# Reordering of the x and B transposes and their evacuations in the SSD mixer, with the order chosen per head group

A Trainium2 kernel in raw Bass, reviewed for correctness before it was run.

## The reference

~~~python
import math
import jax, jax.numpy as jnp
from jax import lax
import numpy as np
D_MODEL = 1024
BATCH = 1
SEQ = 256
DEPTH = 2
DEC_BATCH = 8
DEC_SEQ = 16
PAST_LEN = 512
CHUNK = 64
N_A = max(1, DEPTH // 2)
N_B = DEPTH - N_A
EPS = 1e-6
D_FF = 2816
PLE_DIM = 256
SSM_EXPAND = 2
D_INNER = SSM_EXPAND * D_MODEL
SSM_HEAD_DIM = 64
SSM_HEADS = D_INNER // SSM_HEAD_DIM
SSM_GROUPS = 4
SSM_HPG = SSM_HEADS // SSM_GROUPS
D_STATE = 128
CONV_W = 4
GN = SSM_GROUPS * D_STATE
CONV_DIM = D_INNER + 2 * GN
IN_A = D_INNER + CONV_DIM + SSM_HEADS
SSD_CHUNK = CHUNK
MLA_HEADS = 16
Q_LORA = 512
KV_LORA = 256
QK_NOPE = 64
QK_ROPE = 32
V_HEAD = 64
ROPE_BASE = 10000.0
ATTN_SCALE = (QK_NOPE + QK_ROPE) ** -0.5
Q_BLOCK = 128
kernel_name = 'yoco_ssd_mla_macaron_stream_step'
def rmsnorm(x, g):
    xf = x.astype(jnp.float32)
    y = xf * lax.rsqrt(jnp.mean(xf * xf, axis=-1, keepdims=True) + EPS)
    return (y * g.astype(jnp.float32)).astype(x.dtype)
def swiglu(u, wg, wu, wd):
    return (jax.nn.silu(u @ wg) * (u @ wu)) @ wd
def rope(x, pos):
    half = QK_ROPE // 2
    inv = ROPE_BASE ** (-jnp.arange(half, dtype=jnp.float32) / half)
    ang = pos.astype(jnp.float32)[:, None] * inv[None, :]
    shape = (pos.shape[0],) + (1,) * (x.ndim - 3) + (half,)
    cos = jnp.cos(ang).reshape(shape)
    sin = jnp.sin(ang).reshape(shape)
    xf = x.astype(jnp.float32)
    x1, x2 = xf[..., :half], xf[..., half:]
    return jnp.concatenate([x1 * cos - x2 * sin, x1 * sin + x2 * cos], axis=-1).astype(x.dtype)
def causal_conv(u, buf, w, b):
    T = u.shape[1]
    up = jnp.concatenate([buf.astype(u.dtype), u], axis=1)
    y = b + sum(up[:, k:k + T] * w[k] for k in range(CONV_W))
    return y, up[:, -(CONV_W - 1):]
def ssd_scan(x, dt, A, Bm, Cm, s0):
    b, T = x.shape[0], x.shape[1]
    L = min(SSD_CHUNK, T)
    nc = T // L
    f32 = jnp.float32
    xdt = (x.astype(f32) * dt[..., None]).reshape(b, nc, L, SSM_GROUPS, SSM_HPG, SSM_HEAD_DIM)
    a = (dt * A).reshape(b, nc, L, SSM_GROUPS, SSM_HPG)
    Bc = Bm.astype(f32).reshape(b, nc, L, SSM_GROUPS, D_STATE)
    Cc = Cm.astype(f32).reshape(b, nc, L, SSM_GROUPS, D_STATE)
    causal = jnp.tril(jnp.ones((L, L), dtype=bool))
    def step(s, inp):
        xk, ak, bk, ck = inp
        acs = jnp.cumsum(ak, axis=1)
        at = jnp.moveaxis(acs, 1, -1)
        seg = jnp.exp(jnp.where(causal, at[..., :, None] - at[..., None, :], -jnp.inf))
        cb = jnp.einsum('blgn,bsgn->bgls', ck, bk)
        y_diag = jnp.einsum('bghls,bsghp->blghp', cb[:, :, None] * seg, xk)
        y_off = jnp.einsum('blgn,bghpn->blghp', ck, s) * jnp.exp(acs)[..., None]
        to_end = jnp.exp(acs[:, -1:] - acs)
        s_new = s * jnp.exp(acs[:, -1])[..., None, None] + jnp.einsum('blgn,blghp->bghpn', bk, xk * to_end[..., None])
        return s_new, y_diag + y_off
    sw = lambda t: jnp.swapaxes(t, 0, 1)
    s_init = s0.astype(f32).reshape(b, SSM_GROUPS, SSM_HPG, SSM_HEAD_DIM, D_STATE)
    s_fin, y = lax.scan(step, s_init, (sw(xdt), sw(a), sw(Bc), sw(Cc)))
    y = sw(y).reshape(b, T, SSM_HEADS, SSM_HEAD_DIM)
    return y, s_fin.reshape(b, SSM_HEADS, SSM_HEAD_DIM, D_STATE)
def mamba2_mixer(u, conv_buf, ssm_state, w_in, conv_w, conv_b, dt_bias, A_log, Dp, norm_g, w_out):
    b, T, _ = u.shape
    zxbcdt = u @ w_in
    z = zxbcdt[..., :D_INNER]
    xbc = zxbcdt[..., D_INNER:D_INNER + CONV_DIM]
    dt_raw = zxbcdt[..., D_INNER + CONV_DIM:]
    xbc, new_buf = causal_conv(xbc, conv_buf, conv_w, conv_b)
    xbc = jax.nn.silu(xbc)
    xs = xbc[..., :D_INNER].reshape(b, T, SSM_HEADS, SSM_HEAD_DIM)
    Bm = xbc[..., D_INNER:D_INNER + GN].reshape(b, T, SSM_GROUPS, D_STATE)
    Cm = xbc[..., D_INNER + GN:].reshape(b, T, SSM_GROUPS, D_STATE)
    dt = jax.nn.softplus(dt_raw.astype(jnp.float32) + dt_bias.astype(jnp.float32))
    A = -jnp.exp(A_log.astype(jnp.float32))
    y, s_new = ssd_scan(xs, dt, A, Bm, Cm, ssm_state)
    y = y + Dp.astype(jnp.float32)[:, None] * xs.astype(jnp.float32)
    y = y.reshape(b, T, D_INNER).astype(u.dtype)
    y = rmsnorm(y * jax.nn.silu(z), norm_g)
    return y @ w_out, new_buf, s_new
def mla_kv_side(h, pos, ln_kv, w_kv_a, kv_norm, kr_norm):
    kv = rmsnorm(h, ln_kv) @ w_kv_a
    c_kv = rmsnorm(kv[..., :KV_LORA], kv_norm)
    k_rope = rope(rmsnorm(kv[..., KV_LORA:], kr_norm), pos)
    return c_kv, k_rope
def mla_expand(c_kv, w_kv_b, k_norm):
    b, S, _ = c_kv.shape
    kvb = (c_kv @ w_kv_b).reshape(b, S, MLA_HEADS, QK_NOPE + V_HEAD)
    k_nope = rmsnorm(kvb[..., :QK_NOPE], k_norm)
    return k_nope, kvb[..., QK_NOPE:]
def mla_queries(u, pos, w_dq, q_norm, w_q_b, qn_nope, qn_rope):
    b, T, _ = u.shape
    cq = rmsnorm(u @ w_dq, q_norm)
    q = (cq @ w_q_b).reshape(b, T, MLA_HEADS, QK_NOPE + QK_ROPE)
    q_nope = rmsnorm(q[..., :QK_NOPE], qn_nope)
    q_rope = rope(rmsnorm(q[..., QK_NOPE:], qn_rope), pos)
    return q_nope, q_rope
def attend(q_nope, q_rope, k_nope, k_rope, v, q_pos, k_pos):
    s = (jnp.einsum('bqhd,bkhd->bhqk', q_nope, k_nope)
         + jnp.einsum('bqhr,bkr->bhqk', q_rope, k_rope)).astype(jnp.float32) * ATTN_SCALE
    mask = (k_pos // CHUNK)[None, :] <= (q_pos // CHUNK)[:, None]
    s = jnp.where(mask[None, None], s, -jnp.inf)
    p = jax.nn.softmax(s, axis=-1).astype(v.dtype)
    return jnp.einsum('bhqk,bkhd->bqhd', p, v)
def attend_blocked(q_nope, q_rope, k_nope, k_rope, v, pos):
    b, T = q_nope.shape[0], q_nope.shape[1]
    nb = T // Q_BLOCK
    qn = jnp.swapaxes(q_nope.reshape(b, nb, Q_BLOCK, MLA_HEADS, QK_NOPE), 0, 1)
    qr = jnp.swapaxes(q_rope.reshape(b, nb, Q_BLOCK, MLA_HEADS, QK_ROPE), 0, 1)
    qp = pos.reshape(nb, Q_BLOCK)
    out = lax.map(lambda a: attend(a[0], a[1], k_nope, k_rope, v, a[2], pos), (qn, qr, qp))
    return jnp.swapaxes(out, 0, 1).reshape(b, T, MLA_HEADS, V_HEAD)
def setup_inputs(seed: int = 0) -> dict:
    key = jax.random.key(seed)
    ks = iter(jax.random.split(key, 64))
    f32 = jnp.float32
    def nrm(shape, fan_in):
        return jax.random.normal(next(ks), shape, f32) * fan_in ** -0.5
    def gain(shape):
        return 1.0 + 0.05 * jax.random.normal(next(ks), shape, f32)
    x_prompt = jax.random.normal(next(ks), (BATCH, SEQ, D_MODEL), f32)
    x_sample = jax.random.normal(next(ks), (DEC_BATCH, DEC_SEQ, D_MODEL), f32)
    p_prompt = jax.random.normal(next(ks), (DEPTH, BATCH, SEQ, PLE_DIM), f32)
    p_sample = jax.random.normal(next(ks), (DEPTH, DEC_BATCH, DEC_SEQ, PLE_DIM), f32)
    state_conv = jax.random.normal(next(ks), (N_A, DEC_BATCH, CONV_W - 1, CONV_DIM), f32)
    state_ssm = 0.1 * jax.random.normal(next(ks), (N_A, DEC_BATCH, SSM_HEADS, SSM_HEAD_DIM, D_STATE), f32)
    cache_kv_latent = jax.random.normal(next(ks), (DEC_BATCH, PAST_LEN, KV_LORA), f32)
    cache_k_rope = jax.random.normal(next(ks), (DEC_BATCH, PAST_LEN, QK_ROPE), f32)
    ln_ffn1 = gain((DEPTH, D_MODEL))
    w1_gate = nrm((DEPTH, D_MODEL, D_FF), D_MODEL)
    w1_up = nrm((DEPTH, D_MODEL, D_FF), D_MODEL)
    w1_down = nrm((DEPTH, D_FF, D_MODEL), D_FF)
    ln_mix = gain((DEPTH, D_MODEL))
    ln_ffn2 = gain((DEPTH, D_MODEL))
    w2_gate = nrm((DEPTH, D_MODEL, D_FF), D_MODEL)
    w2_up = nrm((DEPTH, D_MODEL, D_FF), D_MODEL)
    w2_down = nrm((DEPTH, D_FF, D_MODEL), D_FF)
    ln_ple = gain((DEPTH, D_MODEL))
    w_ple_in = nrm((DEPTH, PLE_DIM, D_MODEL), PLE_DIM)
    w_ple_gate = nrm((DEPTH, D_MODEL, D_MODEL), D_MODEL)
    a_in_proj = nrm((N_A, D_MODEL, IN_A), D_MODEL)
    a_conv_w = nrm((N_A, CONV_W, CONV_DIM), CONV_W)
    a_conv_b = 0.01 * jax.random.normal(next(ks), (N_A, CONV_DIM), f32)
    dt0 = jnp.exp(jax.random.uniform(next(ks), (N_A, SSM_HEADS), f32, math.log(1e-3), math.log(1e-1)))
    a_dt_bias = dt0 + jnp.log(-jnp.expm1(-dt0))
    a_A_log = jnp.log(jax.random.uniform(next(ks), (N_A, SSM_HEADS), f32, 1.0, 16.0))
    a_D = 1.0 + 0.1 * jax.random.normal(next(ks), (N_A, SSM_HEADS), f32)
    a_norm = gain((N_A, D_INNER))
    a_out_proj = nrm((N_A, D_INNER, D_MODEL), D_INNER)
    ln_kv = gain((D_MODEL,))
    w_kv_a = nrm((D_MODEL, KV_LORA + QK_ROPE), D_MODEL)
    kv_norm = gain((KV_LORA,))
    kr_norm = gain((QK_ROPE,))
    w_kv_b = nrm((KV_LORA, MLA_HEADS * (QK_NOPE + V_HEAD)), KV_LORA)
    k_norm = gain((QK_NOPE,))
    b_w_dq = nrm((N_B, D_MODEL, Q_LORA), D_MODEL)
    b_q_norm = gain((N_B, Q_LORA))
    b_w_q_b = nrm((N_B, Q_LORA, MLA_HEADS * (QK_NOPE + QK_ROPE)), Q_LORA)
    b_qn_nope = gain((N_B, QK_NOPE))
    b_qn_rope = gain((N_B, QK_ROPE))
    b_w_o = nrm((N_B, MLA_HEADS * V_HEAD, D_MODEL), MLA_HEADS * V_HEAD)
    return {'x_prompt': x_prompt, 'x_sample': x_sample, 'p_prompt': p_prompt, 'p_sample': p_sample,
            'state_conv': state_conv, 'state_ssm': state_ssm,
            'cache_kv_latent': cache_kv_latent, 'cache_k_rope': cache_k_rope,
            'ln_ffn1': ln_ffn1, 'w1_gate': w1_gate, 'w1_up': w1_up, 'w1_down': w1_down,
            'ln_mix': ln_mix, 'ln_ffn2': ln_ffn2, 'w2_gate': w2_gate, 'w2_up': w2_up, 'w2_down': w2_down,
            'ln_ple': ln_ple, 'w_ple_in': w_ple_in, 'w_ple_gate': w_ple_gate,
            'a_in_proj': a_in_proj, 'a_conv_w': a_conv_w, 'a_conv_b': a_conv_b, 'a_dt_bias': a_dt_bias,
            'a_A_log': a_A_log, 'a_D': a_D, 'a_norm': a_norm, 'a_out_proj': a_out_proj,
            'ln_kv': ln_kv, 'w_kv_a': w_kv_a, 'kv_norm': kv_norm, 'kr_norm': kr_norm,
            'w_kv_b': w_kv_b, 'k_norm': k_norm,
            'b_w_dq': b_w_dq, 'b_q_norm': b_q_norm, 'b_w_q_b': b_w_q_b,
            'b_qn_nope': b_qn_nope, 'b_qn_rope': b_qn_rope, 'b_w_o': b_w_o}
def reference(x_prompt, x_sample, p_prompt, p_sample, state_conv, state_ssm, cache_kv_latent, cache_k_rope,
              ln_ffn1, w1_gate, w1_up, w1_down, ln_mix, ln_ffn2, w2_gate, w2_up, w2_down,
              ln_ple, w_ple_in, w_ple_gate,
              a_in_proj, a_conv_w, a_conv_b, a_dt_bias, a_A_log, a_D, a_norm, a_out_proj,
              ln_kv, w_kv_a, kv_norm, kr_norm, w_kv_b, k_norm,
              b_w_dq, b_q_norm, b_w_q_b, b_qn_nope, b_qn_rope, b_w_o):
    def run_group(x, p, pos, conv_in, ssm_in, past_ckv, past_kr):
        b, T = x.shape[0], x.shape[1]
        h = x
        convs, ssms = [], []
        ckv_new = kr_new = k_nope = v = k_rope_all = k_pos = None
        for i in range(DEPTH):
            h = h + 0.5 * swiglu(rmsnorm(h, ln_ffn1[i]), w1_gate[i], w1_up[i], w1_down[i])
            u = rmsnorm(h, ln_mix[i])
            if i < N_A:
                mix, cbuf, sst = mamba2_mixer(u, conv_in[i], ssm_in[i], a_in_proj[i], a_conv_w[i], a_conv_b[i],
                                              a_dt_bias[i], a_A_log[i], a_D[i], a_norm[i], a_out_proj[i])
                convs.append(cbuf)
                ssms.append(sst)
            else:
                j = i - N_A
                q_nope, q_rope = mla_queries(u, pos, b_w_dq[j], b_q_norm[j], b_w_q_b[j], b_qn_nope[j], b_qn_rope[j])
                if past_ckv is None:
                    o = attend_blocked(q_nope, q_rope, k_nope, k_rope_all, v, pos)
                else:
                    o = attend(q_nope, q_rope, k_nope, k_rope_all, v, pos, k_pos)
                mix = o.reshape(b, T, MLA_HEADS * V_HEAD) @ b_w_o[j]
            h = h + mix
            h = h + 0.5 * swiglu(rmsnorm(h, ln_ffn2[i]), w2_gate[i], w2_up[i], w2_down[i])
            h = h + (p[i] @ w_ple_in[i]) * jax.nn.sigmoid(rmsnorm(h, ln_ple[i]) @ w_ple_gate[i])
            if i == N_A - 1:
                ckv_new, kr_new = mla_kv_side(h, pos, ln_kv, w_kv_a, kv_norm, kr_norm)
                if past_ckv is None:
                    ckv_all, k_rope_all, k_pos = ckv_new, kr_new, pos
                else:
                    ckv_all = jnp.concatenate([past_ckv.astype(ckv_new.dtype), ckv_new], axis=1)
                    k_rope_all = jnp.concatenate([past_kr.astype(kr_new.dtype), kr_new], axis=1)
                    k_pos = jnp.arange(past_ckv.shape[1] + T, dtype=jnp.int32)
                k_nope, v = mla_expand(ckv_all, w_kv_b, k_norm)
        return h, jnp.stack(convs), jnp.stack(ssms), ckv_new, kr_new
    pos_p = jnp.arange(x_prompt.shape[1], dtype=jnp.int32)
    conv0 = jnp.zeros((N_A, x_prompt.shape[0], CONV_W - 1, CONV_DIM), x_prompt.dtype)
    ssm0 = jnp.zeros((N_A, x_prompt.shape[0], SSM_HEADS, SSM_HEAD_DIM, D_STATE), jnp.float32)
    y_prompt, conv_p, ssm_p, kv_p, kr_p = run_group(x_prompt, p_prompt, pos_p, conv0, ssm0, None, None)
    past_len = cache_kv_latent.shape[1]
    pos_s = past_len + jnp.arange(x_sample.shape[1], dtype=jnp.int32)
    y_sample, conv_s, ssm_s, kv_s, kr_s = run_group(x_sample, p_sample, pos_s, state_conv, state_ssm,
                                                    cache_kv_latent, cache_k_rope)
    return (y_prompt, y_sample, conv_p, ssm_p, kv_p, kr_p, conv_s, ssm_s, kv_s, kr_s)
_drawn_inputs = setup_inputs
def setup_inputs(seed=0):
    import zlib
    import numpy as np
    out = dict(_drawn_inputs(seed))
    spreads = {}
    factors = {'ln_ffn2': 2.973,
     'ln_ple': 6.21,
     'a_conv_b': 3.724,
     'k_norm': 8.0,
     'b_q_norm': 8.0,
     'b_qn_nope': 8.0,
     'b_qn_rope': 42.633}
    for name, (base, spread) in spreads.items():
        noise = np.random.default_rng([zlib.crc32(name.encode()), seed]).standard_normal(out[name].shape)
        drawn = base * np.exp(spread * noise) if base else spread * noise
        out[name] = __import__('jax').numpy.asarray(drawn.astype(out[name].dtype))
    for name, factor in factors.items():
        out[name] = (out[name] * factor).astype(out[name].dtype)
    return out
~~~

## The kernel before

This version passed the check below.

Parts that the change does not touch are left out, as marked.

~~~python
import concourse.bass as bass
from concourse import mybir
from contextlib import ExitStack
import numpy as np
F32 = mybir.dt.float32
F32R = mybir.dt.float32r
ALU = mybir.AluOpType
ACT = mybir.ActivationFunctionType
AX = mybir.AxisListType
P = 128
D_MODEL = 1024
SEQ, STREAMS, STEPS = 256, 8, 16
TOK = SEQ + STREAMS * STEPS
TT = TOK // P
KD = D_MODEL // P
D_FF = 2816
KF = D_FF // P
PLE = 256
D_INNER = 2048
HEADS, HD, GROUPS, N = 32, 64, 4, 128
HPG = HEADS // GROUPS
CONV_W = 4
CONV_DIM = D_INNER + 2 * GROUPS * N
KC = CONV_DIM // P
PAST = 512
KEYS = PAST + STEPS
MH, NOPE, ROPE, VH = 16, 64, 32, 64
QD = NOPE + ROPE
Q_LORA, KV_LORA = 512, 256
SCALE = (NOPE + ROPE) ** -0.5
EPS = 1e-6
SLOTS = 4
AHEAD = 3
STAGES = [("gu0", 44), ("dn0", 24), ("mix", 57), ("gu1", 44), ("dn1", 24), ("pi0", 2), ("pg0", 8),
          ("kv", 3), ("gu2", 44), ("dn2", 24), ("dq", 4), ("qb", 8), ("wo", 8), ("gu3", 44),
          ("dn3", 24), ("pi1", 2), ("pg1", 8)]
DN_TILES = (8, 7, 7)
BASE, WIDTH = {}, []
# ... lines 39 to 43 left out
NBLK = len(WIDTH)
NORMS = 8
WARM = 20
# ... lines 47 to 56 left out
MIX_ORDER = mix_order()
def build(nc, T):
    ctx = ExitStack()
    with ctx:
        def sb(name, shape, dt=F32, c=ctx):
            return c.enter_context(nc.sbuf_tensor(name, shape, dt))
        def sem(name):
            return ctx.enter_context(nc.semaphore(name))
# ... lines 65 to 70 left out
        gains = sb("gains", [P, NORMS + 1, KD])
        ident = sb("ident", [P, P])
        ones = sb("ones", [P, P])
        std = sb("std", [P, TOK])
# ... lines 75 to 78 left out
        pair = [ctx.enter_context(nc.psum_tensor(f"pair{i}", [P, 2, 512], F32)) for i in range(4)]
# ... lines 80 to 85 left out
        XPW = 3 + SEQ + STREAMS * (3 + STEPS)
        CW = XPW - 3
        SAMP0 = 3 + SEQ
        with ExitStack() as ssd:
# ... lines 90 to 97 left out
            zs = sb("zs", [P, 4, TOK], F32, ssd)
            xsT = sb("xsT", [P, 4, TOK], F32, ssd)
            BC = sb("BC", [P, 2, TOK], F32, ssd)
            xw = sb("xw", [P, TT, 512], F32, ssd)
# ... lines 102 to 124 left out
            S = sb("S", [P, STREAMS, 512], F32, ssd)
# ... lines 126 to 169 left out
        OL = lowB[:, :].rearrange("p (k b h q) -> p k b h q", k=2, b=STREAMS, h=MH)
# ... lines 171 to 183 left out
        PT = rstd
# ... lines 185 to 225 left out
        conv_ready = sem("conv_ready")
        conv_done = sem("conv_done")
        z_done = sem("z_done")
        dt_dve = sem("dt_dve")
# ... lines 230 to 234 left out
        acs_ready = sem("acs_ready")
        da_ready = sem("da_ready")
        xt_ps = sem("xt_ps")
        bt_ps = sem("bt_ps")
        y_rstd = sem("y_rstd")
# ... lines 240 to 346 left out
        MIX, PI, PG, KV, DQ, QB, WO = (BASE[x] for x in ("mix", "pi0", "pg0", "kv", "dq", "qb", "wo"))
        PIN_BANK, PG_BANK = (4, 5, 6, 0, 1, 2, 3, 4), (5, 6, 0, 1)
        KV_BANK = (2, 3, 5)
        ITEMS = 6
        EX_BANK = (0, 1, 4, 5)
        UNITS = 2 * STREAMS
        QC_BANK = (0, 1, 6, 7)
        HEAD_BANK = (0, 6, 1, 7)
        CRED = SLOTS
        IN_BANK = (6, 7, 1, 2, 6, 7, 6, 7, 6, 7)
# ... lines 357 to 364 left out
        NORM_BANK = (7, 3, 7, 7, 7, 7, 7, 7)
# ... lines 366 to 373 left out
        SORDER = [b for e in range(2) for b in range(e, STREAMS, 2)]
# ... lines 375 to 380 left out
        acs_rows = nc.dram_tensor("acs_rows", (HEADS, TOK), F32, kind="Internal").ap()
        rs_rows = nc.dram_tensor("rs_rows", (STREAMS, MH, KEYS), F32, kind="Internal").ap()
        kr_rows = nc.dram_tensor("kr_rows", (ROPE, STREAMS * STEPS), F32, kind="Internal").ap()
        def rs_past(b0, b1, at, n):
            return bass.AP(rs_rows.tensor, b0 * MH * KEYS + at, [[KEYS, MH * (b1 - b0)], [1, n]])
        def rs_spread(u):
            return bass.AP(rs_rows.tensor, u * (MH // 2) * KEYS, [[KEYS, MH // 2], [0, STEPS], [1, KEYS]])
        def kr_spread(b):
            return bass.AP(kr_rows.tensor, b * STEPS, [[0, 3], [STREAMS * STEPS, ROPE], [1, STEPS]])
        def acs_spread(g, t):
            return bass.AP(acs_rows.tensor, HPG * g * TOK + t * P, [[0, P], [TOK, HPG], [1, P]])
        def sq_in(k):
            return (tg, tu, rstd)[k // 2][:, k % 2, :] if k < 6 else sqt[:, :] if k == 6 else sqacc[:, 1, :]
# ... lines 394 to 440 left out
        def _(pool):
# ... lines 442 to 457 left out
            pool.memset(xp[:, :, :], 0.0).then_inc(filled, 1)
            pool.dma_start(ident[:, :], T["ident"]).then_inc(const_ld, 16)
            for t, name in ((cstate, "cstate"), (cw, "cw"), (dcol, "dcol"), (ang, "ang"), (mask, "mask"),
                            (same, "same"), (ind, "ind"), (par, "par"), (dts, "dts")):
# ... lines 462 to 472 left out
            for g in range(GROUPS):
                if g == 0:
                    pool.wait_ge(da_ready, 1)
                    pool.dma_start(acs_rows, acsT[:, :]).then_inc(const_ld, 16)
                    pool.wait_ge(const_ld, 176)
# ... lines 478 to 537 left out
            for b in range(STREAMS):
# ... lines 539 to 541 left out
                if b == 2:
                    pool.wait_ge(rs_ev, 1)
                    pool.dma_start(bass.AP(rs_rows.tensor, PAST, [[KEYS, MH], [MH * KEYS, STREAMS], [1, STEPS]]),
                                   rsT2[0:MH, P:2 * P]).then_inc(rs_st, 16)
                elif b == 3:
# ... lines 547 to 594 left out
        def _(act):
            A = nc.scalar.activation
# ... lines 597 to 616 left out
            def gate_up(u, m=None):
                base = BASE[f"gu{u}"]
                def pair(i, n0, last=False):
                    for j in range(2):
# ... lines 621 to 623 left out
                        A(tg[:, j, :], tg[:, j, :], ACT.Silu).then_inc(sg_ready, 1)
                        if j == 0 or not last:
                            hi_split(n + 5, i)
                        act.wait_ge(a_ready, i * 2 + (fs + 1))
                        A(ah[:, i * 2 + (n0 // 2 + j), :], tu[:, j, :], ACT.Copy).then_inc(ah_ready, 1)
                hi_split(base + 3)
                if m is not None:
                    norm_std(m)
                act.preload_act_table(ACT.Silu)
# ... lines 633 to 677 left out
            def silu(g, b):
                s = b % 2
                act.wait_ge(conv_ready, 6 * g + b + 1)
                dst = xsT[:, b, :] if b < 4 else BC[:, b - 4, :]
                A(dst[:, 0:SEQ], cy[:, s, 0:SEQ], ACT.Silu)
                A(dst[:, SEQ:TOK].rearrange("p (s t) -> p s t", t=STEPS), samp(cy[:, s, :])[:, :, 0:STEPS],
                  ACT.Silu).then_inc(conv_done, 1)
            def in_proj(g, b):
                s = b % 2
# ... lines 687 to 720 left out
            def decay_exps():
# ... lines 722 to 724 left out
                A(dec[:, 0:STREAMS, :], bank[5][:, 0:STREAMS * HEADS].rearrange("p (s h) -> p s h", h=HEADS), ACT.Exp)
                A(dec[:, STREAMS, :], bank[0][:, 128:160], ACT.Exp).then_inc(da_ready, 1)
            def seg_diff(g, t):
                act.wait_ge(seg_ld[t], 16 * (g + 1))
# ... lines 729 to 745 left out
            for g in range(GROUPS):
# ... lines 747 to 764 left out
                if g:
                    seg_diff(g, 1)
                if g and not last:
                    out_proj(g - 1, 2)
                in_proj(g, 5)
                if g == 0:
                    silu(0, 5)
                elif not last:
                    seg_diff(g, 2)
                    out_proj(g - 1, 3)
# ... lines 775 to 792 left out
                for i in range(4):
                    z_gate(g, i)
                if not last:
                    for i in range(4):
                        y_split(g, i)
# ... lines 798 to 1076 left out
        def _(dve):
            V = nc.vector
# ... lines 1079 to 1098 left out
            def gate_up(u, m, norm_sums=None, behind=None):
                base, r = BASE[f"gu{u}"], rstd[:, m % 2, :]
                def pair(i, n0, last=False):
                    for j in range(2):
# ... lines 1103 to 1108 left out
                        V.tensor_tensor(tu[:, j, :], tg[:, j, :], tu[:, j, :], ALU.mult).then_inc(a_ready, 1)
                        if j == 0 or not last:
                            lo_split(n + 5, i)
                        dve.wait_ge(ah_ready, i * 2 + (fs + 1))
                        f = i * 2 + (n0 // 2 + j)
                        V.tensor_tensor(al[:, f, :], tu[:, j, :], ah[:, f, :].bitcast(F32), ALU.subtract).then_inc(al_ready, 1)
                if norm_sums is not None:
                    norm_sums()
                lo_split(base + 3)
                if behind is not None:
                    behind()
                if m != 4:
# ... lines 1121 to 1243 left out
            def b_rows(g):
                dve.wait_ge(bt_ps, g + 1)
                step(V.tensor_copy(Brow[:, :, :], bank[3][:, 0:TOK].rearrange("p (t n) -> p t n", t=TT)))
                V.tensor_tensor(Bm[:, :, :], bc(Brow[:, 2, :], (P, 2, P), 1), bc(par[:, :], (P, 2, P), 2), ALU.mult)
                dve.wait_ge(conv_done, 6 * g + 6)
                dve.wait_ge(filled, 3)
                V.tensor_copy(bass.AP(Cm, 0, [[STREAMS * 32, P], [64, STREAMS // 2], [32 + STEPS, 2], [1, STEPS]]),
                              BC[:, 1, SEQ:TOK].rearrange("p (j e t) -> p j e t", e=2, t=STEPS)).then_inc(bm_ready, 1)
            def x_rows(g, t):
                hd, hs = (P, HPG, HD), slice(HPG * g, HPG * g + HPG)
                dve.wait_ge(xt_ps, 3 * g + t + 1)
                v3 = xdt[:, t, :].rearrange("p (h d) -> p h d", h=HPG)
                step(V.tensor_tensor(v3, bank[t][:, :].rearrange("p (h d) -> p h d", h=HPG), bc(dtR[:, t, hs], hd, 2),
# ... lines 1257 to 1290 left out
                    dve.wait_ge(s_dec, 8 * g + i + 1)
                    V.tensor_tensor(S[:, b, :], S[:, b, :], state_bank(g, i)[:, :], ALU.add).then_inc(state_ready, 1)
            def y_rows(g):
                dve.wait_ge(y_tile_ps, 3 * g + 3)
                for i in range(5):
                    if i < 4:
                        dve.wait_ge(z_done, 4 * g + i + 1)
                        V.scalar_tensor_tensor(out=xsT[:, i, :], in0=xsT[:, i, :], scalar=dcol[:, 4 * g + i:4 * g + i + 1],
                                               in1=bank[i][:, 0:TOK], op0=ALU.mult, op1=ALU.add).then_inc(y_evac, 1)
                        dve.wait_ge(y_evac, 4 * g + i + 1)
                        V.tensor_tensor(zs[:, i, :], zs[:, i, :], xsT[:, i, :], ALU.mult).then_inc(y_ready, 1)
                    if i:
                        dve.wait_ge(yh_ready, 4 * g + i)
                        V.scalar_tensor_tensor(out=y_lo(g, i - 1), in0=zs[:, i - 1, :],
                                               scalar=ang[:, 4 * g + i - 1:4 * g + i], in1=y_hi(g, i - 1).bitcast(F32),
                                               op0=ALU.mult, op1=ALU.subtract).then_inc(yl_ready, 1)
            def f_add(g, b):
                two = slice(2 * b, 2 * b + 2)
                dve.wait_ge(blk, CRED + out_block(g, b) + 1)
                if g == 0:
                    V.tensor_copy(facc[:, two, :], f_pair(g, b)).then_inc(f_evac, 2)
                else:
                    V.tensor_tensor(facc[:, two, :], facc[:, two, :], f_pair(g, b), ALU.add).then_inc(f_evac, 2)
            def y_square_sum(g):
                for i in range(4):
                    dve.wait_ge(y_sq, 4 * g + i + 1)
                    if g or i > 1:
                        dve.wait_ge(sq_step, y_summed(g) + i - 4)
                        V.tensor_tensor(sqacc[:, 0, :], sqacc[:, 0, :], zs[:, i, :], ALU.add).then_inc(sq_step, 1)
                    elif i == 1:
                        V.tensor_tensor(sqacc[:, 0, :], zs[:, 0, :], zs[:, 1, :], ALU.add).then_inc(sq_step, 1)
            def out_proj(g, b):
                lo_split(out_block(g, b) + 3)
                f_add(g, b)
            def residual_part(b):
                two = slice(2 * b, 2 * b + 2)
                dve.wait_ge(f_evac, 8 * (GROUPS - 1))
                step(V.tensor_tensor(facc[:, two, :], facc[:, two, :], bc(rstd[:, 0, :], (P, 2, TOK), 1), ALU.mult))
                step(V.tensor_tensor(h[:, two, :], h[:, two, :], facc[:, two, :], ALU.add))
            def residual(b):
                two = slice(2 * b, 2 * b + 2)
                if 0 < b < 3:
                    f_add(GROUPS - 1, b)
                if b < 3:
                    dve.wait_ge(f_evac, 8 * (GROUPS - 1) + 2 * b + 2)
                    src = facc[:, two, :]
                else:
                    dve.wait_ge(blk, CRED + out_block(GROUPS - 1, b) + 1)
                    src = f_pair(GROUPS - 1, b)
                step(V.tensor_tensor(facc[:, two, :], src, bc(rstd[:, 0, :], (P, 2, TOK), 1), ALU.mult))
                V.tensor_tensor(h[:, two, :], h[:, two, :], facc[:, two, :], ALU.add).then_inc(h_new, 2)
            dt_step(0)
            evac(0, 0)
            conv(0, 0)
            evac(0, 1)
            dt_step(1)
            conv(0, 1)
            dt_step(2)
            for g in range(GROUPS):
                last = g == GROUPS - 1
                if g:
                    in_proj(g, 0)
                    evac(g, 1)
                    state_add(g - 1, 2)
                    conv(g, 1)
                    state_add(g - 1, 3)
                in_proj(g, 2)
                if g == 0:
                    dt_step(3)
                if g:
                    out_proj(g - 1, 0)
                in_proj(g, 3)
                if g:
                    y_square_sum(g - 1)
                if g:
                    out_proj(g - 1, 1)
                in_proj(g, 4)
                if g == 0:
                    dt_step(6)
                elif not last:
                    out_proj(g - 1, 2)
                in_proj(g, 5)
                if g and not last:
                    out_proj(g - 1, 3)
                in_proj(g, 6)
                b_rows(g)
                g_mask(g)
                if g == 0:
                    dve.wait_ge(da_ready, 1)
                for t in range(TT):
                    x_rows(g, t)
                in_proj(g, 7)
                state_first(g)
                y_old(g, 1)
                decay_cb(g, 0)
                in_proj(g, 8)
                y_old(g, 0)
                state_second(g)
                decay_cb(g, 1)
                if g:
                    decay_cb(g, 2)
                in_proj(g, 9)
                if g == 0:
                    decay_cb(g, 2)
                state_add(g, 0)
                state_add(g, 1)
                y_rows(g)
            n = out_block(GROUPS - 1, 0)
            f_add(GROUPS - 2, 2)
            lo_split(n + 1)
            f_add(GROUPS - 2, 3)
            lo_split(n + 2)
            dve.wait_ge(y_std, 1)
            step(V.reciprocal(rows[:, 0, :], rows[:, 0, :]))
            V.tensor_tensor(std[:, :].rearrange("p (t l) -> p t l", t=TT), bc(ident[:, :], (P, TT, P), 1),
                            bc(rows[:, 0, :], (P, TT, P), 2), ALU.mult).then_inc(y_rstd, 1)
            lo_split(n + 3)
            f_add(GROUPS - 1, 0)
            dve.wait_ge(y_std, 2)
            for b in range(2):
                residual(b)
                lo_split(n + 4 + b)
                x_lo(2, 2 * b)
                x_lo(2, 2 * b + 1)
                if b == 0:
                    residual_part(3)
            residual(2)
            residual(3)
            for k in range(4, KD):
                x_lo(2, k)
            lo_split(n + 6)
            def norm_square_sum():
                dve.wait_ge(sq_step, y_summed(GROUPS - 1) + 2)
                step(V.tensor_tensor(sqacc[:, 0, :], facc[:, 0, :], facc[:, 1, :], ALU.add))
                for k in range(2, KD):
                    if k == 4:
                        state_add(GROUPS - 1, 2)
                    dve.wait_ge(sq_step, y_summed(GROUPS - 1) + k + 1)
                    ins = V.tensor_tensor(sqacc[:, 0, :], sqacc[:, 0, :], facc[:, k, :], ALU.add)
                    if k < KD - 1:
                        step(ins)
                    else:
                        ins.then_inc(sq_done, 1)
            gate_up(1, 2, norm_square_sum, lambda: state_add(GROUPS - 1, 3))
            down(1, 3)
            ple_dve(0, 3)
            kx_lo(KD - 1)
            lo_split(KV + 3)
            lo_split(KV + 4)
            for k in range(KD - 2):
                x_lo(4, k)
            lo_split(KV + 5)
            for k in range(KD - 2, KD):
                x_lo(4, k)
            def token_rows(x):
                dve.wait_ge(row_std, x + 1)
                V.reciprocal(rows[:, x, :], rows[:, x, :]).then_inc(rows_ready, 1)
                dve.wait_ge(rows_ready, x + 1)
            token_rows(0)
            dve.wait_ge(blk, CRED + KV + 3)
            for t in range(TT):
                V.tensor_scalar(kvr[:, t, :], bank[KV_BANK[t]][:, 0:KV_LORA + ROPE], rows[:, 0, t:t + 1], None,
                                ALU.mult).then_inc(kvr_ready, 1)
            norm_rstd(4)
            H2 = ROPE // 2
            dve.wait_ge(filled, 4)
            for t in range(TT):
                dve.wait_ge(kv_std, t + 1)
                step(V.reciprocal(rsc[:, t, 4:6], rsc[:, t, 2:4]))
                V.scalar_tensor_tensor(out=ckv[:, t, :], in0=kvr[:, t, 0:256], scalar=rsc[:, t, 4:5], in1=kvg[:, 0:256],
                                       op0=ALU.mult, op1=ALU.mult)
                x = krot[:, t, 0, :]
                step(V.scalar_tensor_tensor(out=x, in0=kvr[:, t, 256:288], scalar=rsc[:, t, 5:6], in1=kvg[:, 256:288],
                                            op0=ALU.mult, op1=ALU.mult))
                kr = krow[:, t, NOPE:QD]
# ... lines 1466 to 1586 left out
            for y in range(MH // 2):
                more = y + 1 < MH // 2
                for i in range(8):
                    past_sums(8 * y + i)
                    if i == 4 and not more:
                        keys_split(0)
                    if i == 2 and more:
# ... lines 1594 to 1606 left out
                    if y in (3, 4) and i == 0:
                        z, b0 = ((xh, 0), (xl, 4))[y - 3]
                        dve.wait_ge(rope_ld, 80)
                        V.tensor_tensor(z[NOPE:QD, :, SEQ:TOK],
                                        Qs[NOPE:QD, b0:b0 + 4, :, :].rearrange("p b h q -> p (b h q)").rearrange(
                                            "p (k c) -> p k c", k=KD), z[NOPE:QD, :, SEQ:TOK].bitcast(F32),
                                        ALU.subtract).then_inc(stack_lo, 1)
                    if not more and i < 3:
                        dve.wait_ge(past_std, 1)
                        V.reciprocal(ksq[:, :, 2 * i:2 * i + 2], ksq[:, :, 2 * i:2 * i + 2]).then_inc(past_rstd, 1)
# ... lines 1617 to 1683 left out
            ple_dve(1, 7)
        @block.tensor
        def _(pe):
            M = nc.tensor.matmul
# ... lines 1688 to 1703 left out
            X = (lambda k: xh[:, k, :], lambda k: xl[:, k, :])
# ... lines 1705 to 1736 left out
                        if j == 0:
                            pe.wait_ge(al_ready, KF * u + k0 + w)
                        weights(n)
                        product(bank[j % 4][:, 0:TOK], n % SLOTS, 0, w, lambda k: ah[:, k0 + k, :],
                                lambda k: al[:, k0 + k, :], b == 0, b == 2).then_inc(blk, 1)
                        k0 += w
            def ple_pe(l, m):
                pe.wait_ge(pl_ready, l + 1)
                for i in range(2):
                    n = BASE[f"pi{l}"] + i
                    weights(n)
                    for jj in range(4):
                        if i and jj == 3:
                            pe.wait_ge(pin_ready, 8 * l + 1)
                        elif i or jj == 3:
                            pe.wait_ge(h_new, 8 * m + (jj + 6 if i else 5))
                        ins = product(bank[PIN_BANK[4 * i + jj]][:, 0:TOK], n % SLOTS, 2 * jj, 2 * jj + 2, lambda k: phi[:, k % 2, :],
                                      lambda k: plo[:, k % 2, :], True, True)
                    ins.then_inc(blk, 1)
                    if i == 0:
                        norm_sum(m)
                pe.wait_ge(pin_ready, 8 * l + 4)
                pe.wait_ge(xl_ready, 8 * (m + 1))
                for j in range(KD):
                    n = BASE[f"pg{l}"] + j
                    weights(n)
                    if j == 3:
                        pe.wait_ge(pin_ready, 8 * l + 5)
                    if j >= 4:
                        pe.wait_ge(pg_evac, 8 * l + j - 3)
                    product(bank[PG_BANK[j % 4]][:, 0:TOK], n % SLOTS, 0, KD, *X, True, True).then_inc(blk, 1)
            pe.wait_ge(filled, 1)
            for _ in range(WARM):
                M(bank[6][:, 0:P], ones[:, :], ones[:, :], start=True, stop=True)
            gate_up(0, 0)
            down(0, 1)
            weights(MIX)
            for k in range(KD):
                pe.wait_ge(xl_ready, 8 + k + 1)
                ins = product(bank[4][:, 0:TOK], MIX % SLOTS, k, k + 1, *X, k == 0, k == KD - 1)
            ins.then_inc(blk, 1)
            norm_sum(1)
            def in_proj(g, b):
                n = in_block(g, b)
                weights(n)
                if b >= 4:
                    pe.wait_ge(in_evac, 10 * g + b - 3 if b < 6 else 10 * g + b - 1)
                elif g and b >= 2:
                    pe.wait_ge(y_evac, 4 * (g - 1) + b)
                elif g:
                    pe.wait_ge(state_ready, 8 * (g - 1) + b + 1)
                product(bank[IN_BANK[b]][:, 0:TOK], n % SLOTS, 0, KD, *X, True, True).then_inc(blk, 1)
            def out_proj(g, b):
                n = out_block(g, b)
                weights(n)
                for x in range(2):
                    j = 2 * b + x
                    if b == 0 and g < GROUPS - 1:
                        pe.wait_ge(state_ready, 8 * g + 6)
                    elif g == GROUPS - 2 and b >= 2:
                        pe.wait_ge(y_evac, 4 * (g + 1) + j - 3)
                    else:
                        pe.wait_ge(f_evac, 8 * g + j - (3 if g == GROUPS - 1 else 1))
                    for k in range(4):
                        if j == 0:
                            pe.wait_ge(yl_ready, 4 * g + k + 1)
                        ins = product(f_bank(g, j)[:, 0:TOK], n % SLOTS, 4 * x + k, 4 * x + k + 1,
                                      lambda k: y_hi(g, k % 4), lambda k: y_lo(g, k % 4), k == 0, k == 3)
                ins.then_inc(blk, 1)
            def dt_turn():
                pe.wait_ge(dt_ready, 1)
                pe.wait_ge(const_ld, 160)
                for t in range(TT):
                    ins = nc.tensor.transpose(bank[5][:, 32 * t:32 * t + 32], dt_heads[:, tiles(t)], ident[0:HEADS, 0:HEADS])
                ins.then_inc(dtT_ps, 1)
            def decay_sums():
                pe.wait_ge(dtR_ready, 1)
                for t in range(TT):
                    M(bank[0][:, 32 * t:32 * t + 32], mask[:, t, :], aR[:, t, :], start=True, stop=True)
                    M(bank[0][:, 96 + 32 * t:128 + 32 * t], ones[:, :] if t < 2 else same[:, :], aR[:, t, :],
                      start=True, stop=True)
                for t in range(TT):
                    M(bank[4][0:HEADS, tiles(t)], aR[:, t, :], mask[:, t, :], start=True, stop=True)
                M(bank[5][:, 0:STREAMS * HEADS], ones[:, :], am.rearrange("p s h -> p (s h)"), start=True,
                  stop=True).then_inc(dtT_ps, 1)
            def turns(g):
                pe.wait_ge(conv_done, 6 * g + 4)
                if g:
                    pe.wait_ge(state_ready, 8 * g)
                else:
                    pe.wait_ge(acs_ready, 1)
                    pe.wait_ge(da_ready, 1)
                for t in range(TT):
                    for i in range(4):
                        ins = nc.tensor.transpose(bank[t][:, tiles(i)], xsT[:, i, tiles(t)], ident[:, :])
                    ins.then_inc(xt_ps, 1)
                pe.wait_ge(conv_done, 6 * g + 5)
                for t in range(TT):
                    ins = nc.tensor.transpose(bank[3][:, tiles(t)], BC[:, 0, tiles(t)], ident[:, :])
                ins.then_inc(bt_ps, 1)
                pe.wait_ge(conv_done, 6 * g + 6)
                if g:
                    pe.wait_ge(f_evac, 8 * g - (4 if g == GROUPS - 1 else 0))
                for t in range(TT):
                    ins = M(bank[5][:, tiles(t)], BC[:, 0, tiles(t)], BC[:, 1, tiles(t)], start=True, stop=True)
                ins.then_inc(g_ps, 1)
            def first_states(g):
                pe.wait_ge(xw_ready, 3 * g + 1)
                M(bank[4][:, :], Brow[:, 0, :], xw[:, 0, :], start=True, stop=True).then_inc(state_ps, 1)
                pe.wait_ge(s_ld, 16 * (g + 1))
                pe.wait_ge(bm_ready, g + 1)
                for e in range(2):
                    for j in range(4):
                        b = 2 * j + e
                        ins = M(bank[3][32 * j:32 * j + 32, :], Cm[:, b, :], S[:, b, :], start=e == 0, stop=e == 1)
                    ins.then_inc(s_read, 1)
                pe.wait_ge(gm_ready, g + 1)
                pe.wait_ge(xw_ready, 3 * g + 2)
                M(bank[5][:, :], Brow[:, 1, :], xw[:, 1, :], start=True, stop=True).then_inc(state_ps, 1)
            def old_state(g):
                pe.wait_ge(s1_ready, 2 * g + 1)
                M(bank[4][:, :], BC[:, 1, tiles(1)], S1[:, :], start=True, stop=True).then_inc(y_old_ps, 1)
            def y_tile(g, t):
                pe.wait_ge(decay_cb_ready, 3 * g + t + 1)
                if t == 0:
                    pe.wait_ge(xw_ready, 3 * g + 3)
                    pe.wait_ge(yo_ready, 2 * g + 1)
                else:
                    pe.wait_ge(yo_ready, 2 * g + 2)
                if t:
                    for i in range(4):
                        nc.tensor.transpose(bank[i][:, tiles(t)], yoff[:, t - 1, tiles(i)], ident[:, :])
                for i in range(4):
                    for e in range(2):
                        hh = 2 * i + e
                        ins = M(bank[i][HD * e:HD * e + HD, tiles(t)], xdt[:, t, hh * HD:hh * HD + HD],
                                seg[:, t, tiles(hh)], start=t == 0, stop=True, skip_group_check=True)
                ins.then_inc(y_tile_ps, 1)
            def sample_states(g, e):
                if e == 0:
                    pe.wait_ge(in_evac, 10 * g + 10)
                    pe.wait_ge(yo_ready, 2 * g + 2)
                    pe.wait_ge(s1_ready, 2 * g + 2)
                else:
                    pe.wait_ge(state_ready, 8 * g + 4)
                    if g < GROUPS - 1:
                        pe.wait_ge(y_evac, 4 * g + 4)
                    else:
                        pe.wait_ge(y_std, 2)
                for j in range(4):
                    rows32 = slice(32 * j, 32 * j + 32)
                    ins = M(state_bank(g, 4 * e + j)[:, :], Bm[rows32, e, :], xw[rows32, 2, :], start=True, stop=True)
                ins.then_inc(state_ps, 1)
            for g in range(GROUPS):
                last = g == GROUPS - 1
                in_proj(g, 0)
                in_proj(g, 1)
                if g == 0:
                    dt_turn()
                if g:
                    sample_states(g - 1, 1)
                in_proj(g, 2)
                if g:
                    out_proj(g - 1, 0)
                in_proj(g, 3)
                if g:
                    out_proj(g - 1, 1)
                in_proj(g, 4)
                if g == 0:
                    decay_sums()
                elif not last:
                    out_proj(g - 1, 2)
                in_proj(g, 5)
                if g and not last:
                    out_proj(g - 1, 3)
                in_proj(g, 6)
                turns(g)
                in_proj(g, 7)
                first_states(g)
                in_proj(g, 8)
                old_state(g)
                y_tile(g, 0)
                in_proj(g, 9)
                y_tile(g, 1)
                sample_states(g, 0)
                y_tile(g, 2)
            out_proj(GROUPS - 2, 2)
            out_proj(GROUPS - 2, 3)
            pe.wait_ge(sq_step, y_summed(GROUPS - 1))
            pe.wait_ge(y_sq, 4 * GROUPS)
            for t in range(TT):
                M(bank[5][:, t:t + 1], sqacc[:, 0, tiles(t)], ones[:, 0:1], start=True, stop=False)
# ... lines 1929 to 1963 left out
            for t in range(TT):
                for k in range(2):
                    nc.tensor.transpose(bank[5 + k][:, tiles(t)], ckv[:, t, tiles(k)], ident[:, :])
                ins = nc.tensor.transpose(bank[4][0:QD, tiles(t)], krow[:, t, :], ident[:, :])
            ins.then_inc(cT_ps, 1)
            down(2, 5)
# ... lines 1970 to 1983 left out
            for t in range(TT):
                pe.wait_ge(cqn_ready, t + 1)
                for k in range(4):
                    ins = nc.tensor.transpose(bank[4 + k][:, tiles(t)], cqr[:, t, tiles(k)], ident[:, :])
            ins.then_inc(cq_turn_ps, 1)
            def q_transpose(e):
# ... lines 1990 to 1992 left out
                for hh in range(4):
                    ins = nc.tensor.transpose(bank[6 + e % 2][0:QD, tiles(hh)], q_rows(e)[:, hh, :], ident[:, :])
                ins.then_inc(q_turn_ps, 1)
            for cg in range(4):
# ... lines 1997 to 2030 left out
            for w in range(ITEMS):
                if w + 3 < ITEMS:
                    expand(w + 3)
                if w < 4:
# ... lines 2035 to 2037 left out
                    for hh in range(8):
                        ins = nc.tensor.transpose(bank[2 + hh // 4][0:QD, tiles(hh % 4)], kn[:, w % 2, QD * hh:QD * hh + QD], ident[:, :])
                    ins.then_inc(key_turn_ps, 1)
            def p_values(v):
# ... lines 2042 to 2053 left out
            def rs_turn(out, b0, b1):
                for st in range(4):
                    ins = nc.tensor.transpose(out[0:MH * (b1 - b0), tiles(st)], ksq[:, st, b0:b1, :].rearrange("p b h -> p (b h)"),
                                              ident[:, :])
                ins.then_inc(rs_turn_ps, 1)
            def past_expand(w):
# ... lines 2060 to 2081 left out
            for y in range(MH // 2):
# ... lines 2083 to 2087 left out
                if y == 0:
                    nc.tensor.transpose(bank[2][0:MH, 384:512], rsn[:, :], ident[:, :]).then_inc(rs_turn_ps, 1)
                if y == 0:
                    pe.wait_ge(vp_ev, 4)
                for x in (2 * y, 2 * y + 1):
                    pe.wait_ge(p_ready, x + 1)
                    for j in range(3):
                        ins = nc.tensor.transpose(bank[2 if x % 2 else 6][:, tiles(j)], Pb[:, x % 2, tiles(j)], ident[:, :])
                    ins.then_inc(pt_ps, 1)
                past_expand(8 * y + 4)
# ... lines 2098 to 2166 left out
            for u in range(UNITS):
# ... lines 2168 to 2180 left out
                for j in range(5):
                    ins = nc.tensor.transpose(bank[6][:, tiles(j)] if j < 4 else bank[0][:, 0:P], Pb[:, u % 2, tiles(j)], ident[:, :])
                ins.then_inc(pt_ps, 1)
            s_values(UNITS - 2)
# ... lines 2185 to 2219 left out
def kernel(**inp):
    import concourse.bacc as bacc
    from concourse.bass_utils import run_bass_kernel_spmd
    A = {k: np.asarray(v) for k, v in inp.items()}
# ... lines 2224 to 2271 left out
    arr["gains"] = np.stack([col(v) for v in norm_gains], 1)
    arr["ident"] = np.eye(P, dtype=f32)
    arr["cstate"] = A["state_conv"][0].reshape(STREAMS, 3, KC, P).transpose(3, 2, 0, 1).reshape(P, KC, STREAMS * 3)
    arr["cw"] = np.concatenate([A["a_conv_w"][0], A["a_conv_b"]], 0).reshape(CONV_W + 1, KC, P).transpose(2, 1, 0)
# ... lines 2276 to 2287 left out
    pos = np.concatenate([np.arange(SEQ), np.tile(PAST + np.arange(STEPS), STREAMS)]).astype(f32)
    ang_ = pos[:, None] * inv[None, :]
    arr["cos"] = np.tile(np.cos(ang_).astype(f32), 2).reshape(TT, P, -1).transpose(1, 0, 2)
    arr["sin"] = np.tile(np.sin(ang_).astype(f32), 2).reshape(TT, P, -1).transpose(1, 0, 2)
# ... lines 2292 to 2305 left out
    arr["krcT"] = np.tile(A["cache_k_rope"].transpose(0, 2, 1), (1, 3, 1))
# ... lines 2307 to 2309 left out
    T = {}
    sent = {}
    for name, a in arr.items():
        sent[f"in_{name}"] = np.ascontiguousarray(a)
        T[name] = nc.dram_tensor(f"in_{name}", a.shape, F32, kind="ExternalInput").ap()
    for name, shape in outs.items():
        T[name] = nc.dram_tensor(f"out_{name}", shape, F32, kind="ExternalOutput").ap()
# ... lines 2317 to 2332 left out
~~~

## The change

The change shortens the stretch between the last convolution block and the first state matmul of each SSD group. In the first and last groups the tensor engine still turns x first, so the vector engine now evacuates and scales x tile 0 while the B transposes and the C·B product run. In the two middle groups the vector engine takes B and the mask first, so the tensor engine turns B and forms C·B before it turns x. The x transposes become a helper, `x_turns`, that `turns` calls at one of two points.

~~~diff
--- before.py
+++ after.py
@@ -1372,13 +1372,15 @@
                 in_proj(g, 5)
                 if g and not last:
                     out_proj(g - 1, 3)
                 in_proj(g, 6)
+                if g == 0:
+                    dve.wait_ge(da_ready, 1)
+                if g in (0, GROUPS - 1):
+                    x_rows(g, 0)
                 b_rows(g)
                 g_mask(g)
-                if g == 0:
-                    dve.wait_ge(da_ready, 1)
-                for t in range(TT):
+                for t in range(1 if g in (0, GROUPS - 1) else 0, TT):
                     x_rows(g, t)
                 in_proj(g, 7)
                 state_first(g)
                 y_old(g, 1)
@@ -1818,19 +1820,23 @@
                 for t in range(TT):
                     M(bank[4][0:HEADS, tiles(t)], aR[:, t, :], mask[:, t, :], start=True, stop=True)
                 M(bank[5][:, 0:STREAMS * HEADS], ones[:, :], am.rearrange("p s h -> p (s h)"), start=True,
                   stop=True).then_inc(dtT_ps, 1)
+            def x_turns(g):
+                pe.wait_ge(conv_done, 6 * g + 4)
+                for t in range(TT):
+                    for i in range(4):
+                        ins = nc.tensor.transpose(bank[t][:, tiles(i)], xsT[:, i, tiles(t)], ident[:, :])
+                    ins.then_inc(xt_ps, 1)
             def turns(g):
-                pe.wait_ge(conv_done, 6 * g + 4)
+                ends = g in (0, GROUPS - 1)
                 if g:
                     pe.wait_ge(state_ready, 8 * g)
                 else:
                     pe.wait_ge(acs_ready, 1)
                     pe.wait_ge(da_ready, 1)
-                for t in range(TT):
-                    for i in range(4):
-                        ins = nc.tensor.transpose(bank[t][:, tiles(i)], xsT[:, i, tiles(t)], ident[:, :])
-                    ins.then_inc(xt_ps, 1)
+                if ends:
+                    x_turns(g)
                 pe.wait_ge(conv_done, 6 * g + 5)
                 for t in range(TT):
                     ins = nc.tensor.transpose(bank[3][:, tiles(t)], BC[:, 0, tiles(t)], ident[:, :])
                 ins.then_inc(bt_ps, 1)
@@ -1839,8 +1845,10 @@
                     pe.wait_ge(f_evac, 8 * g - (4 if g == GROUPS - 1 else 0))
                 for t in range(TT):
                     ins = M(bank[5][:, tiles(t)], BC[:, 0, tiles(t)], BC[:, 1, tiles(t)], start=True, stop=True)
                 ins.then_inc(g_ps, 1)
+                if not ends:
+                    x_turns(g)
             def first_states(g):
                 pe.wait_ge(xw_ready, 3 * g + 1)
                 M(bank[4][:, :], Brow[:, 0, :], xw[:, 0, :], start=True, stop=True).then_inc(state_ps, 1)
                 pe.wait_ge(s_ld, 16 * (g + 1))
~~~

## The check

The check is the build for the chip, then a run in the instruction-level simulator with its race detector on. The run must end, and the outputs must be finite and agree with the reference within bounds. The ways it can end:

A. it passes
B. a data race: two accesses to the same memory (SBUF, PSUM or DRAM) that nothing orders, a PSUM bank conflict among them
C. a semaphore race: a wait that different increments can meet, or an increment or clear that is not ordered with a wait and can change what the wait sees
D. deadlock or hang: instructions wait on each other for ever, whether the build finds the cycle, the simulator stops, or the run times out
E. NaN or inf turns up in an output or on the way
F. wrong values: finite, but they differ from the reference by more than the check allows
G. a read of memory that was never written or still holds another tile's data, or an access out of bounds
H. the build refuses the kernel: no space, an operand or instruction that the hardware rules do not allow, or a check of the builder such as low-precision accumulation
I. the chip stops the program with an error

## The review, before the run

**`Brow` in groups 0 and 3 (least trusted).** The writer is the vector engine, in `b_rows`: `step(V.tensor_copy(Brow[:, :, :], bank[3][:, 0:TOK]...))`. The tensor engine first reads it in `first_states`: `pe.wait_ge(xw_ready, 3 * g + 1)` and then `M(bank[4][:, :], Brow[:, 0, :], xw[:, 0, :], ...)`. `pe.wait_ge(bm_ready, g + 1)`, which does imply `b_rows`, comes only after that matmul.

Before the change, `b_rows(g)` preceded `x_rows(g, 0)` in the vector program. `xw_ready` at 3g+1 therefore also meant that `Brow` had landed.

Now, for `g in (0, GROUPS - 1)`, `x_rows(g, 0)` comes first. The waits in `first_states` and `y_tile` imply one `xw_ready` increment per tile. `xw_ready` thus reaches 1 (g=0) or 10 (g=3) before the `Brow` copy is issued.

Other tensor-engine waits that might cover the gap, between `turns(g)` and that matmul:
- `in_proj(g, 7)` waits `in_evac` at 10g+7-1 = 10g+6. That covers blocks 0 to 5, all evacuated before `b_rows`.
- `weights(n)` for block 7 needs a low split three blocks ahead, by the pattern `lo_split(out_block(g, b) + 3)`. In both groups blocks 4, 5, 6, 7 are consecutive, so that split belongs to block 4, also before `b_rows`.
- `conv_done`, `state_ready`, `acs_ready`, `da_ready` and `f_evac` in `turns` all come from earlier work.
- `bt_ps` goes from the tensor engine to the vector engine, the wrong way.

Nothing orders the copy before the read. The Trainium skill's "Trainium Architecture — The Big Picture" says that engines run in parallel and synchronise only through semaphores.

In time the copy probably wins. After x tile 0 the tensor engine still has eight x transposes, three B transposes, three C·B matmuls and a block of at least eight K steps. The vector engine has one x tile and one 384-column copy. The values may therefore be right, but an order check sees an unordered write and read. If the timing slipped, group 0 would read `Brow` before its first write and group 3 would read group 2's B.

**Middle groups.** The vector engine keeps `b_rows`, `g_mask`, then `x_rows` 0 to 2, so `xw_ready` 3g+1 still implies `Brow`. Safe.

**Banks 0 to 2 in `x_turns`.** `pe.wait_ge(state_ready, 8 * g)` still stands ahead of either call. Banks 1 and 2 were used by blocks 2 and 3, and `in_proj(g, 6)` has already waited `in_evac` 10g+5. Safe.

**Bank 0 evacuated while banks 1 and 2 are written.** `xt_ps` counts per tile, and x tile t uses its own bank. Counts stay three per group. Safe.

**Banks 3 and 5.** B still waits `conv_done` 6g+5. C·B still waits 6g+6 and, for g>0, `f_evac`. In the middle groups `conv_done` 6g+4 is met by then. Safe.

**Reuse of `xdt` and `xw` tile 0 in group 3.** The earlier `x_rows(3, 0)` waits `xt_ps` 10, which follows group 2's readers in tensor program order. `sample_states` reads only tile 2. Safe.

**`dec` in group 0.** `dve.wait_ge(da_ready, 1)` moved ahead of the early `x_rows`. `turns(0)` waits for it before any transpose, so the vector engine was already behind it. No new cycle.

**Deadlock in the middle groups.** C·B waits `f_evac` 8g, and all four `f_add` calls of group g-1 precede `b_rows`. The x turns depend on nothing that needs `xw_ready`. Safe.

**Numerics, shapes and space.** The arithmetic, operands and allocation are unchanged.

The remaining doubt is the hidden tail of `x_rows`, if something there delayed the first `xw_ready` increment past `b_rows`. It would have to follow a copy issued later on the same engine, which is implausible.

Chances: A 9%, B 83%, C 1%, D 2%, E 1%, F 1%, G 2%, H 1%, I 0%.

Forecast: B

## The result

The version failed with a data race.

~~~text
RaceCondition: Single-core race (core 0)
READ(Brow) without proper synchronization with prior op WRITE(Brow) which is DVE instruction #248, but this READ is only synchronized with DVE instructions through #247.
Prior Instruction I-3496 : DVE TensorCopy wait:S[bt_ps]>=1 out=[dt.float32@Brow_set:[[384, 128], [1, 384]]] in=[dt.float32@pair1_set+512:[[1024, 128], [1, 384]]]  update:S[dve_chain]++1
Current Instruction I-7041 :  PE Matmult wait:S[xw_ready]>=1 out=[dt.float32@pair2_set:[[1024, 128], [1, 512]]] in=[dt.float32@xw_set:[[1536, 128], [1, 512]], dt.float32@Brow_set:[[384, 128], [1, 128]]] start_tensor_calc=True stop_tensor_calc=True tile_size=(128, 128) tile_position=(0, 0)  update:S[state_ps]++1
~~~

## The repair

A later version passed the same check. Against the failing version:

~~~diff
--- before.py
+++ after.py
@@ -1843,22 +1843,22 @@
                 pe.wait_ge(conv_done, 6 * g + 6)
                 if g:
                     pe.wait_ge(f_evac, 8 * g - (4 if g == GROUPS - 1 else 0))
                 for t in range(TT):
                     ins = M(bank[5][:, tiles(t)], BC[:, 0, tiles(t)], BC[:, 1, tiles(t)], start=True, stop=True)
                 ins.then_inc(g_ps, 1)
                 if not ends:
                     x_turns(g)
             def first_states(g):
+                pe.wait_ge(bm_ready, g + 1)
                 pe.wait_ge(xw_ready, 3 * g + 1)
                 M(bank[4][:, :], Brow[:, 0, :], xw[:, 0, :], start=True, stop=True).then_inc(state_ps, 1)
                 pe.wait_ge(s_ld, 16 * (g + 1))
-                pe.wait_ge(bm_ready, g + 1)
                 for e in range(2):
                     for j in range(4):
                         b = 2 * j + e
                         ins = M(bank[3][32 * j:32 * j + 32, :], Cm[:, b, :], S[:, b, :], start=e == 0, stop=e == 1)
                     ins.then_inc(s_read, 1)
                 pe.wait_ge(gm_ready, g + 1)
                 pe.wait_ge(xw_ready, 3 * g + 2)
                 M(bank[5][:, :], Brow[:, 1, :], xw[:, 1, :], start=True, stop=True).then_inc(state_ps, 1)
             def old_state(g):
~~~

## Which parts matter

Each of these was run through the same check:

- only the part of the repair at lines 1852 to 1852 (from `pe.wait_ge(xw_ready, 3 * g + 1)`) of the failing version: passed the check
- only the part of the repair at lines 1855 to 1855 (from `pe.wait_ge(bm_ready, g + 1)`) of the failing version: failed with a data race, as before

## Why

**The fault.** The new lines `if g in (0, GROUPS - 1):` / `x_rows(g, 0)` put x tile 0 ahead of `b_rows(g)` in the vector engine's program. This broke a promise that `first_states` relied on without stating it.

`first_states` begins with `pe.wait_ge(xw_ready, 3 * g + 1)`. It then issues `M(bank[4][:, :], Brow[:, 0, :], xw[:, 0, :], ...)`, which reads both `xw` and `Brow`. The wait names only the `xw` side.

Before the change, `b_rows(g)` came before `x_rows(g, 0)` on the vector engine. The increment for x tile 0 therefore came after the copy `step(V.tensor_copy(Brow[:, :, :], bank[3][:, 0:TOK]...))`, and the one wait covered both operands. The wait that really stands for `b_rows`, `pe.wait_ge(bm_ready, g + 1)`, came after this first matmul.

**How the message comes about.** The copy in the message waits for `S[bt_ps]>=1`. `b_rows` waits for `g + 1`, so this is g = 0. The matmul waits for `S[xw_ready]>=1`, and 3·0+1 = 1, so it is the same group.

With the new order, x tile 0's increment can satisfy that wait before the copy has run. The matmul is "only synchronized with DVE instructions through #247", and the copy is #248, the very next one. This fits #247 being the end of `x_rows(0, 0)`, though the tail of `x_rows` is left out.

Group 3 has the same order: `xw_ready` reaches 3·3+1 = 10 before its `Brow` copy. The tool names only the first case, so no run shows group 3 by itself. In groups 1 and 2 `b_rows` still precedes every `x_rows`, so the old implication holds there.

**The repair.** It inserts `pe.wait_ge(bm_ready, g + 1)` before the `xw_ready` wait and deletes the later copy of the same wait. The runs of the parts decide between the two:
- The insertion alone passed.
- The deletion alone failed with the same race.

The insertion is therefore the whole cure. `bm_ready` is incremented by the `Cm` copy, the last instruction of `b_rows`. That copy follows the `step` copy into `Brow`, whose update in the message is `S[dve_chain]++1`. In `first_states` the tensor engine now reads `Brow` after its group's `b_rows` is finished, in groups 0 and 3 as in the others.

This is a real ordering of the producer before the consumer, and not a way of quieting the checker. The deletion is tidying: once the wait stands earlier on the same engine, the later one asks for a value already reached.

The new wait adds no cycle. Of the waits in `b_rows`, `bt_ps` is posted by `turns(g)`, which comes before `first_states(g)` in the tensor program. `conv_done` 6g+6 is awaited by `turns(g)` itself. The full repair ran to its end.

The rest of the change, `x_turns` and the choice by `ends`, stayed as it was in the passing version and is not part of the fault.

**Not settled.** The evidence does not show what the repair does to the running time. It also does not show whether the failing version would have computed wrong numbers in the simulator.

## On a chip

It would be a real hazard on a chip: nothing holds the matmul behind the copy, so in group 0 it could read whatever `Brow` held before its first write, and in group 3 the B rows of group 2. This rests on the code and on the Trainium skill's "Trainium Architecture — The Big Picture", which calls unsynchronised concurrent access to the same memory a real hazard. Whether the timing would lose the race in practice is not shown.

## The review in hindsight

The forecast of B was right, in the buffer and at the pair of instructions that the tool named. The deciding step was to ask what `xw_ready` at 3g+1 had implied before the change, and to see that "`xw_ready` thus reaches 1 (g=0) or 10 (g=3) before the `Brow` copy is issued". The review then closed the other ways out one by one: `in_evac` 10g+6, the weight splits, and the waits in `turns`. The tool's "only synchronized with DVE instructions through #247" agrees that none of them helps.

One remark stays untested: "In time the copy probably wins." It sets the tensor engine's remaining work against one x tile and one copy, and the review allowed for the timing to slip. If the tensor engine did reach the `xw_ready` wait first, x tile 0's increment would release the matmul with the copy still to run, and the copy would have no head start. The forecast did not depend on that remark.

## What to carry to other kernels

When two producers on one engine are swapped, look at every wait on the semaphore of the one that moved earlier, and list all the operands read behind that wait. Here a wait on a later write of the vector engine also covered an earlier write of the same engine, and that cover disappeared with the order. DMAs need not give such cover, since they need not finish in the order in which they were issued. If a semaphore exists for the other operand, wait on it before the first instruction that reads the operand, and not only before a later one. Check each branch by itself when the order depends on the trip: here the vector engine kept its old order in the middle groups and lost it in the end groups.
